# A change to a kernel

A Trainium2 kernel in raw Bass. Each change is traced through the code before it is run; then its result is given, and at the end why.

## The inputs

From the reference program:

~~~python
D_MODEL = 1024
BATCH = 1
SEQ = 1024
DEPTH = 1
DEC_BATCH = 8
DEC_SEQ = 4
PAST_LEN = 1024
PAGE_SIZE = 128
ATT_HEADS = 8
ATT_HEAD_DIM = 64
ATT_QK_W = ATT_HEADS * 2 * ATT_HEAD_DIM
ATT_V_W = ATT_HEADS * 2 * ATT_HEAD_DIM
Q_BLOCK = 128
S5_CH = 16
S5_WIDTH = D_MODEL
S5_GROUPS = S5_WIDTH // S5_CH
S5_STATE = 64
IN_COLS = 2 * ATT_QK_W + ATT_V_W + S5_WIDTH + 2 * D_MODEL
IN_SPLITS = (ATT_QK_W,
             2 * ATT_QK_W,
             2 * ATT_QK_W + ATT_V_W,
             2 * ATT_QK_W + ATT_V_W + S5_WIDTH,
             2 * ATT_QK_W + ATT_V_W + S5_WIDTH + D_MODEL)
PEER_HEADS = 8
PEER_KEY_DIM = 256
PEER_N_KEYS = 128
PEER_N_EXPERTS = PEER_N_KEYS * PEER_N_KEYS
PEER_TOPK = 16
PEER_BLOCK = 128
RMS_EPS = 1e-6
kernel_name = "hybrid_diffattn_s5_peer_step"
~~~

The reference program's inputs, by name, type and shape:

~~~text
x_prompt: float32 [1, 1024, 1024]
x_sample: float32 [8, 4, 1024]
cache_k: float32 [1, 80, 128, 8, 128]
cache_v: float32 [1, 80, 128, 8, 128]
state_s5_re: float32 [1, 8, 64, 64]
state_s5_im: float32 [1, 8, 64, 64]
page_table: int32 [8, 8]
norm_mix_g: float32 [1, 1024]
w_in: float32 [1, 1024, 6144]
lambda_q1: float32 [1, 64]
lambda_k1: float32 [1, 64]
lambda_q2: float32 [1, 64]
lambda_k2: float32 [1, 64]
subln_g: float32 [1, 128]
s5_a_re: float32 [1, 64, 64]
s5_a_im: float32 [1, 64, 64]
s5_log_step: float32 [1, 64]
s5_b_re: float32 [1, 64, 64, 16]
s5_b_im: float32 [1, 64, 64, 16]
s5_c_re: float32 [1, 64, 16, 64]
s5_c_im: float32 [1, 64, 16, 64]
s5_d: float32 [1, 64, 16]
w_glu: float32 [1, 1024, 1024]
b_glu: float32 [1, 1024]
w_proj_att: float32 [1, 1024, 1024]
w_proj_s5: float32 [1, 1024, 1024]
w_out: float32 [1, 1024, 1024]
norm_ffn_g: float32 [1, 1024]
peer_w_query: float32 [1, 1024, 2048]
peer_sub_keys: float32 [1, 8, 2, 128, 128]
peer_u: float32 [1, 16384, 1024]
peer_v: float32 [1, 16384, 1024]
norm_final_g: float32 [1024]
~~~

## The kernel

This version passes the check below. Parts that the changes do not touch are left out, as marked.

~~~python
from contextlib import ExitStack
import math
import numpy as np
import concourse.bass as bass
from concourse import mybir
F32 = mybir.dt.float32
U32 = mybir.dt.uint32
I32 = mybir.dt.int32
ALU = mybir.AluOpType
ACT = mybir.ActivationFunctionType
AX = mybir.AxisListType
P = 128
D = 1024
KC = D // P
SEQ = 1024
NSEQ, NNEW = 8, 4
NS = NSEQ * NNEW
T = SEQ + NS
TT = SEQ // P
NC3 = 3
CW = T // NC3
H = 8
HD = 64
G, PS5, CH = 64, 64, 16
GP = G // 2
ST8 = 8
NCH = SEQ // ST8
PAGES = 8
PH, PK, TOPK = 8, 128, 16
# ... lines 30 to 39 left out
def hybrid_step(nc, dr, out):
    root = ExitStack()
    with root:
        def sem(name):
            return root.enter_context(nc.semaphore(name))
# ... lines 45 to 53 left out
        arena = sbuf(root, "arena", [P, ARENA])
        def lay(at, shape, dt=F32):
            n = int(np.prod(shape))
            assert at + n <= ARENA, (at, shape)
            flat = arena[:, at:at + n]
            if dt != F32:
                flat = flat.bitcast(dt)
            names = [f"d{i}" for i in range(len(shape))]
            if len(shape) == 1:
                return flat
            return flat.rearrange(f"p ({' '.join(names)}) -> p {' '.join(names)}",
                                  **{m: s for m, s in zip(names[1:], shape[1:])})
        NUG = P + NSEQ
        AT_CL, AT_TOE, AT_WS, AT_HS, AT_HH, AT_H0, AT_KS, AT_PW, AT_UG = np.cumsum(
            [0, GP * 2 * 9 * CH, G * P, G * P + 512, 2 * GP * NSEQ, 2 * GP * (NCH + 1), 2 * GP * NSEQ,
             G * P, 9 * 2 * GP]).tolist()
        hT = lay(AT_UG, [KC, T])
        xt = lay(0, [TT + 1, D])
        junk = lay(AT_HH + 2 * D, [D])
        lamv = lay(AT_HH + 3 * D, [4, HD])
        junk2 = lay(AT_HH + 4 * D, [2, HD])
        lam = lay(AT_HH + 5 * D, [4])
        ss = lay(AT_HH + 5 * D + 4, [TT + 1])
        ident_in, const_in, lam_in = sem("ident_in"), sem("const_in"), sem("lam_in")
        x_in = [sem(f"x_in{k}") for k in range(TT + 1)]
        ss_zero, sq_done, ms_done, rt_done, rc_done = sem("ss_zero"), sem("sq_done"), sem("ms_done"), sem("rt_done"), sem("rc_done")
        xa_done, xv_done, xT_done, hT_done = sem("xa_done"), sem("xv_done"), sem("xT_done"), sem("hT_done")
        lam_v, lam_a = sem("lam_v"), sem("lam_a")
# ... lines 82 to 84 left out
        with nc.Block() as block:
# ... lines 86 to 133 left out
            def _(dve):
# ... lines 135 to 144 left out
                for n, (a, b) in enumerate(NORM_GROUPS):
                    dve.wait_ge(sq_done, b)
                    nc.vector.tensor_scalar(ss[:, a:b], ss[:, a:b], 1.0 / D, EPS, ALU.mult, ALU.add).then_inc(ms_done, 1)
# ... lines 148 to 159 left out
                for b in range(2):
                    last = nc.vector.tensor_tensor_reduce(junk2[:, b, :], lamv[:, 2 * b, :], lamv[:, 2 * b + 1, :], 1.0, 0.0,
                                                          ALU.mult, ALU.add, lam[:, b:b + 1])
                last.then_inc(lam_v, 1)
                dve.wait_ge(lam_a, 1)
                nc.vector.tensor_tensor(neg_lam[:, 0:1], lam[:, 3:4], lam[:, 2:3], ALU.subtract).then_inc(lam_v, 1)
                dve.wait_ge(lam_v, 2)
                nc.vector.tensor_scalar(neg_lam[:, 1:2], neg_lam[:, 0:1], -LAM_INIT, None, ALU.add).then_inc(lam_v, 1)
                dve.wait_ge(lam_v, 3)
                nc.vector.memset(neg_lam[:, 0:1], 1.0)
        cl = lay(AT_CL, [GP, 2, 9, CH])
        m_toe = lay(AT_TOE, [G, P])
        ug = lay(AT_UG, [G, NUG])
        hh = lay(AT_HH, [2, GP, NCH + 1])
# ... lines 174 to 180 stand in the diff
        slab = lay(AT_KS, [2, KC, 512])
        us_tok = lay(AT_HH, [G, NNEW, CH])
        us_st = lay(AT_HH, [D])
        bri = lay(AT_HH + 4096, [2, GP, CH])
        cri = lay(AT_HH + 5120, [2, GP, CH])
        bb = lay(AT_HH + 6144, [2, GP, CH])
        tmp = lay(AT_HH + 7168, [GP, CH])
        sm = lay(AT_HH + 7680, [18, GP])
        d_s5 = lay(AT_HH + 7680 + 15 * GP, [G])
        SUP = 8
        NSUP = NCH // SUP
        pl = lay(AT_WS + G * P, [2, GP, SUP])
        dd = lay(AT_HH + 4096, [G, CH])[0:CH]
        l_im2 = pw[:, 0]
        scr_h = nc.dram_tensor("scr_h", (P, KC * T), F32, kind="Internal").ap()
        par_in, slab_in = sem("par_in"), [sem(f"slab_in{k}") for k in range(2)]
        u_ready, u_free = sem("u_ready"), sem("u_free")
        ug_ready, ug_free = sem("ug_ready"), sem("ug_free")
        par_a, par_v, spill = sem("par_a"), sem("par_v"), sem("spill")
# ... lines 200 to 206 stand in the diff
            mul(re, ar, br, ALU.mult)
            mul(t, ai, bi, ALU.mult)
            mul(re, re, t, ALU.subtract)
            mul(im, ar, bi, ALU.mult)
            mul(t, ai, br, ALU.mult)
            if sign > 0:
                mul(im, im, t, ALU.add)
            else:
                par["n"] += 1
                nc.vector.scalar_tensor_tensor(im, im, -1.0, t, ALU.mult, ALU.subtract).then_inc(par_v, 1)
                dve.wait_ge(par_v, par["n"])
        par = {"n": 0}
        with nc.Block() as block:
            @block.sync
            def _(sp):
                for k in range(2):
                    sp.dma_start(slab[:, k, :, :].rearrange("p a b -> p (a b)"), dr["w_mov"][k]).then_inc(slab_in[k], 16)
                for dst, name in ((sm[:, 0, :], "a_re"), (sm[:, 1, :], "a_im"), (sm[:, 2, :], "log_step"),
                                  (bri.rearrange("p r g c -> p (r g c)"), "b_ri"), (cri.rearrange("p r g c -> p (r g c)"), "c_ri"),
                                  (h0.rearrange("p r g q -> p (r g q)"), "h0"), (d_s5[0:CH, :], "d_s5")):
                    sp.dma_start(dst, dr[name]).then_inc(par_in, 16)
                sp.dma_start(scr_h, hT.rearrange("p c t -> p (c t)")).then_inc(spill, 16)
                sp.wait_ge(u_free, ST8 + 2)
                sp.dma_start(scr_us, us_st[0:NS, :]).then_inc(us_out, 16)
                sp.wait_ge(us_out, 16)
                for t in range(NNEW):
                    sp.dma_start(us_tok[0:NSEQ, :, t, :], scr_us.rearrange("(q t) (g c) -> t q g c", t=NNEW, c=CH)[t]).then_inc(us_in, 16)
# ... lines 234 to 250 stand in the diff
                for k in range(2):
                    pe.wait_ge(slab_in[k], 16)
                    for s in U_STEPS:
                        if n >= 4:
                            pe.wait_ge(u_free, n - 3)
                        rows = P if s < ST8 else NS
                        for kc in range(KC):
                            tok = hT[:, kc, s:SEQ:ST8] if s < ST8 else hT[:, kc, SEQ:T]
                            last = nc.tensor.matmul(ps[0:rows, n % 4, :], tok, slab[:, k, kc, :],
# ... lines 260 to 263 left out
                for q in range(G // 4):
# ... lines 265 to 270 left out
                    last.then_inc(ug_ready, 1)
                pe.wait_ge(cl_ready, 1)
                for q in range(G // 8):
                    if q >= 2:
                        pe.wait_ge(k_free, 2 * (q - 1))
                    for j in range(4):
                        gp = 4 * q + j
                        for ri in range(2):
                            for par_ in range(2):
                                half = slice(64 * par_, 64 * par_ + 64)
                                last = nc.tensor.matmul(ps[0:CH, 2 * (q % 2) + par_, j * P:(j + 1) * P],
                                                        bb[half, ri, gp, :], cl[half, gp, ri, 0:ST8, :],
                                                        start=(ri == 0), stop=(ri == 1))
                    last.then_inc(k_ready, 1)
                pe.wait_ge(us_in, 16 * NNEW)
                for g in range(G):
                    last = nc.tensor.matmul(ps[64:P, 7, g * NSEQ:(g + 1) * NSEQ], us_tok[0:NSEQ, g].rearrange("q t c -> q (t c)"),
                                            ident[0:NSEQ, 0:NSEQ], start=True, stop=True)
                last.then_inc(ug_ready, 1)
            @block.scalar
            def _(act):
# ... lines 292 to 299 left out
                for k in range(2):
                    for s in U_STEPS:
                        act.wait_ge(u_ready, n + 1)
                        gs_ = slice(G // 2 * k, G // 2 * (k + 1))
                        rows = P if s < ST8 else NS
                        dst = u_tok[:, gs_, s, :] if s < ST8 else us_st[0:NS, 512 * k:512 * (k + 1)].rearrange("p (g c) -> p g c", c=CH)
                        nc.scalar.activation(dst, ps[0:rows, n % 4, :].rearrange("p (g c) -> p g c", c=CH), ACT.Copy).then_inc(u_free, 1)
                        n += 1
                for q in range(G // 4):
                    act.wait_ge(ug_ready, q + 1)
                    if q == 0:
                        act.wait_ge(spill, 16)
                    nc.scalar.activation(ug[:, 4 * q:4 * q + 4, 0:P], ps[:, 4 + q % 3, :].rearrange("p (g t) -> p g t", g=4),
                                         ACT.Copy).then_inc(ug_free, 1)
# ... lines 314 to 320 stand in the diff
                nc.scalar.activation(ug[64:P, :, P:NUG], ps[64:P, 7, :].rearrange("p (g q) -> p g q", g=G), ACT.Copy).then_inc(ug_free, 1)
            @block.vector
            def _(dve):
                def op(ins):
                    par["n"] += 1
                    ins.then_inc(par_v, 1)
                    dve.wait_ge(par_v, par["n"])
                def mul(o, a, b, how):
                    op(nc.vector.tensor_tensor(o, a, b, how))
                a_re, a_im, dt_, mag, ang, r2, q2 = (sm[:, 0, :], sm[:, 1, :], sm[:, 3, :], sm[:, 4, :], sm[:, 5, :],
# ... lines 331 to 335 left out
                for j in range(2):
                    op(nc.vector.tensor_scalar(q2[:, j, :], ang, 1 / (2 * math.pi), 0.25 * j, ALU.mult, ALU.add))
                op(nc.vector.tensor_scalar(q2, q2, ROUND, None, ALU.add))
                op(nc.vector.tensor_scalar(q2, q2, -ROUND, None, ALU.add))
                for j in range(2):
                    op(nc.vector.scalar_tensor_tensor(r2[:, j, :], q2[:, j, :], -TWO_PI[0], ang, ALU.mult, ALU.add))
                for part in TWO_PI[1:]:
                    op(nc.vector.scalar_tensor_tensor(r2, q2, -part, r2, ALU.mult, ALU.add))
                op(nc.vector.tensor_scalar(r2[:, 1, :], r2[:, 1, :], math.pi / 2, None, ALU.add))
# ... lines 345 to 354 left out
                op(nc.vector.tensor_scalar(t1, pw[:, 1, 0, :], -1.0, None, ALU.add))
                mul(den, a_re, a_re, ALU.mult)
                mul(t0, a_im, a_im, ALU.mult)
                mul(den, den, t0, ALU.add)
# ... lines 359 to 361 left out
                mul(f_re, f_re, t0, ALU.add)
# ... lines 363 to 367 left out
                wide = lambda a: a.unsqueeze(2).broadcast_to([P, GP, CH])
# ... lines 369 to 372 left out
                nc.vector.memset(t0, 0.0).then_inc(cl_ready, 1)
                nc.vector.tensor_tensor(dd, ident[0:CH, 0:CH].unsqueeze(1).broadcast_to([CH, G, CH]),
                                        d_s5[0:CH].unsqueeze(2).broadcast_to([CH, G, CH]), ALU.mult).then_inc(k_d, 1)
                for s in range(ST8):
                    complex_step(dve, mul, wk[:, :, 0, s, :], wk[:, :, 1, s, :], bb[:, 0], bb[:, 1],
                                 wide(pw[:, 7 - s, 0, :]), wide(pw[:, 7 - s, 1, :]), 1, tmp)
                op(nc.vector.tensor_scalar(l_im2[:, 0, :], pw[:, 8, 1, :], -1.0, None, ALU.mult))
                op(nc.vector.tensor_copy(l_im2[:, 1, :], pw[:, 8, 1, :]))
                for r in range(2):
                    op(nc.vector.tensor_copy(pl[:, r, :, 0], pw[:, 8, r, :]))
# ... lines 383 to 391 stand in the diff
        ta, tb = lay(AT_KS + 1536, [2, GP]), lay(AT_KS + 1600, [2, GP])
        wT_ready, wT_free, se_ready, se_free = (sem(n) for n in ("wT_ready", "wT_free", "se_ready", "se_free"))
        sp_out, ss_out, rec, hh_zero = sem("sp_out"), sem("ss_out"), sem("rec"), sem("hh_zero")
        hsup = hh[:, :, :, 1:NCH + 1].rearrange("p r g (s j) -> p r g s j", j=SUP)
        N_LOCAL = 3 * (GP // BG) * (SUP - 1)
        N_CARRIED = N_LOCAL + 4 * (NSUP - 1)
        N_LATE = N_CARRIED + 4 * (GP // BL)
        zs_tok = lay(AT_WS, [NNEW, D])
        late = [lay(AT_WS + NNEW * D + j * BL * NSUP * SUP, [BL, NSUP - 1, SUP - 1]) for j in range(4)]
        z_st = lay(AT_WS + NNEW * D, [2, SEQ])
        t8 = lay(AT_WS + G * P, [GP, NSEQ])
        zs_st = lay(AT_WS + G * P + 256, [KC, NS])
        y_ready, y_free, z_ready, z_free = sem("y_ready"), sem("y_free"), sem("z_ready"), sem("z_free")
# ... lines 405 to 410 stand in the diff
        with nc.Block() as block:
            @block.tensor
            def _(pe):
                def transposes(gp):
                    if gp >= 2:
                        pe.wait_ge(wT_free, gp - 1)
                    for ri in range(2):
                        last = nc.tensor.transpose(ps[:, gp % 2, ri * P:(ri + 1) * P], wk[:, gp, ri], ident[:, :])
                    last.then_inc(wT_ready, 1)
                transposes(0)
                for gp in range(GP):
                    if gp + 1 < GP:
                        transposes(gp + 1)
                    pe.wait_ge(wT_free, gp + 1)
                    if gp >= 2:
                        pe.wait_ge(se_free, gp - 1)
                    for ri in range(2):
                        for par_ in range(2):
                            half = slice(64 * par_, 64 * par_ + 64)
# ... lines 430 to 435 stand in the diff
                    for j in range(8):
                        gp = 8 * q + j
                        o = [ps[0:NSEQ, 4 + 2 * (q % 2) + par_, j * 64:(j + 1) * 64] for par_ in range(2)]
                        for par_ in range(2):
                            nc.tensor.matmul(o[par_], ug[:, 2 * gp + par_, P:NUG], m_toe[:, 2 * gp + par_, 64:P], start=True, stop=False)
                        for ri in range(2):
                            for par_ in range(2):
                                half = slice(64 * par_, 64 * par_ + 64)
                                last = nc.tensor.matmul(o[par_], h0[half, ri, gp, :], cl[half, gp, ri, 1:1 + NNEW, :],
                                                        start=False, stop=(ri == 1))
                    last.then_inc(y_ready, 1)
                pe.wait_ge(y_free, 2 * NYS)
                for c in range(KC):
                    for t in range(NNEW):
                        last = nc.tensor.transpose(ps[:, 4, (c * NNEW + t) * NSEQ:(c * NNEW + t + 1) * NSEQ],
                                                   zs_tok[0:NSEQ, t, c * P:(c + 1) * P], ident[0:NSEQ, 0:NSEQ])
                last.then_inc(zs_ready, 1)
            @block.scalar
            def _(act):
                zs_g = zs_tok.rearrange("p t (g c) -> p t g c", c=CH)
# ... lines 456 to 468 left out
                for q in range(G // 16):
                    act.wait_ge(y_ready, q + 1)
                    for par_ in range(2):
                        for t in range(NNEW):
                            last = nc.scalar.activation(
                                zs_g[0:NSEQ, t, 16 * q + par_:16 * q + 16:2],
                                ps[0:NSEQ, 4 + 2 * (q % 2) + par_, :].rearrange("p (g t c) -> p t g c", g=8, t=NNEW)[:, t],
# ... lines 476 to 478 left out
            def _(dve):
                nc.vector.memset(hh[:, :, :, 0:1], 0.0).then_inc(hh_zero, 1)
                n = 0
                for b in range(GP // BG):
# ... lines 483 to 487 left out
                    for j in range(1, SUP):
# ... lines 489 to 496 left out
                        for r in range(2):
                            last = nc.vector.tensor_tensor(sa[:, r], sa[:, r], sb[:, r], ALU.add)
                        last.then_inc(rec, 1)
                        dve.wait_ge(rec, n + 2)
                        for r in range(2):
                            last = nc.vector.tensor_tensor(nxt[:, r], nxt[:, r], sa[:, r], ALU.add)
# ... lines 503 to 508 left out
                for s in range(1, NSUP):
# ... lines 510 to 515 left out
                    nc.vector.tensor_tensor(nxt, nxt, ta, ALU.add).then_inc(rec, 1)
                    dve.wait_ge(rec, m + 2)
                    nc.vector.tensor_tensor(nxt[:, 0, :], nxt[:, 0, :], tb[:, 0, :], ALU.subtract).then_inc(rec, 1)
                    nc.vector.tensor_tensor(nxt[:, 1, :], nxt[:, 1, :], tb[:, 1, :], ALU.add).then_inc(rec, 1)
# ... lines 520 to 523 left out
            def _(sp):
                sp.wait_ge(rec, N_CARRIED)
                sp.dma_start(out["s5_prompt"], hh[:, :, :, NCH:NCH + 1], allow_slow_non_contiguous=True).then_inc(sp_out, 16)
        AT_Z, AT_S5O, AT_H, AT_MT, AT_WB, AT_GATE = 0, 8448, 11776, 15104, 18432, 21504
# ... lines 528 to 551 left out
        wbuf = [lay(AT_WB + D * k, [D]) for k in range(NWB)]
        gate = lay(AT_GATE, [2, 512])
        w_in = [sem(f"w_in{k}") for k in range(NWB)]
        names = ("acc_ready", "fa", "fv", "gl_used", "prod", "hz_in", "vs_in", "v_ready", "v_free")
        acc_ready, fa, fv, gl_used, prod, hz_in, vs_in, v_ready, v_free = (sem(n) for n in names)
        v_out = [sem(f"v_out{k}") for k in range(2)]
# ... lines 558 to 572 left out
        def load_hT(sp, c):
            lo, hi = chunk_cols(c)
            sp.dma_start(lay(AT_H, [KC, hi - lo]), h_all[:, :, lo:hi]).then_inc(hz_in, 16)
        def load_zT(sp, c):
            lo, hi = chunk_cols(c)
            sp.dma_start(lay(AT_Z, [KC, hi - lo]), z_all[:, :, lo:hi]).then_inc(hz_in, 16)
        with nc.Block() as block:
            @block.sync
            def _(sp):
                sp.wait_ge(rec, N_LATE + 8)
                sp.dma_start(out["s5_sample"], hs.rearrange("p r g q -> p (r g q)")).then_inc(ss_out, 16)
                sp.wait_ge(zs_free, 1)
                sp.dma_start(z_all[:, :, SEQ:T], zs_st).then_inc(zs_out, 16)
                for c in range(KC):
                    sp.wait_ge(z_free, 2 * c + 2)
                    sp.dma_start(z_all[:, c, 0:SEQ], z_st[:, c % 2, :]).then_inc(z_out[c % 2], 16)
                    if c == KC - 3:
                        sp.wait_ge(yp_ready, KC)
# ... lines 591 to 602 stand in the diff
                    pe.wait_ge(yp_free, 2 * c + 2)
                    if c == 0:
                        pe.wait_ge(zs_free, 1)
                    if c >= 2:
                        pe.wait_ge(z_free, 2 * (c - 1))
                    for b in range(2):
                        bank = 4 + 2 * (c % 2) + b
                        for s in range(4):
                            last = nc.tensor.transpose(ps[:, bank, s * P:(s + 1) * P], z_tok[:, 4 * b + s, c * P:(c + 1) * P], ident[:, :])
                        last.then_inc(z_ready, 1)
                for q in range(KC):
                    if q >= 2:
                        pe.wait_ge(yp_free, 2 * (q - 1))
                    pe.wait_ge(rec, N_CARRIED + 4 * (4 * q // BL + 1))
                    for j in range(4):
                        gp = 4 * q + j
                        o = [ps[:, 2 * (q % 2) + par_, j * P:(j + 1) * P] for par_ in range(2)]
                        for par_ in range(2):
                            nc.tensor.matmul(o[par_], ug[:, 2 * gp + par_, 0:P], m_toe[:, 2 * gp + par_, :], start=True, stop=False)
                        for ri in range(2):
                            for par_ in range(2):
                                half = slice(64 * par_, 64 * par_ + 64)
                                last = nc.tensor.matmul(o[par_], hh[half, ri, gp, 0:NCH], cl[half, gp, ri, 1:9, :],
                                                        start=False, stop=(ri == 1))
                    last.then_inc(yp_ready, 1)
# ... lines 628 to 631 left out
            def _(act):
                z_g = z_tok.rearrange("p t (g c) -> p t g c", c=CH)
                for q in range(KC):
                    act.wait_ge(yp_ready, q + 1)
                    for par_ in range(2):
                        for t in range(ST8):
                            last = nc.scalar.activation(
                                z_g[:, t, 8 * q + par_:8 * q + 8:2],
                                ps[:, 2 * (q % 2) + par_, :].rearrange("p (g t c) -> p t g c", g=4, t=ST8)[:, t], ACT.Gelu)
                        last.then_inc(yp_free, 1)
            @block.vector
            def _(dve):
                m = N_CARRIED
                for b in range(GP // BL):
# ... lines 646 to 655 left out
                    nc.vector.tensor_tensor(to[0], to[0], late[0], ALU.add)
                    nc.vector.tensor_tensor(to[1], to[1], late[1], ALU.add).then_inc(rec, 1)
                    dve.wait_ge(rec, m + 2)
                    nc.vector.tensor_tensor(to[0], to[0], late[2], ALU.subtract).then_inc(rec, 1)
                    nc.vector.tensor_tensor(to[1], to[1], late[3], ALU.add).then_inc(rec, 1)
                    m += 4
                assert m == N_LATE
                wide = lambda a: a.unsqueeze(2).broadcast_to([P, GP, NSEQ])
                for dst, src, lam_, how in ((0, 0, 0, ALU.add), (0, 1, 1, ALU.subtract), (1, 0, 1, ALU.add), (1, 1, 0, ALU.add)):
                    dve.wait_ge(rec, m)
                    nc.vector.tensor_tensor(t8, h0[:, src], wide(pw[:, NNEW, lam_, :]), ALU.mult).then_inc(rec, 1)
                    dve.wait_ge(rec, m + 1)
                    nc.vector.tensor_tensor(hs[:, dst], hs[:, dst], t8, how).then_inc(rec, 1)
                    m += 2
                dve.wait_ge(zs_ready, 1)
                nc.vector.tensor_copy(zs_st.rearrange("p c (q t) -> p c t q", t=NNEW),
                                      ps[:, 4, 0:KC * NS].rearrange("p (c t q) -> p c t q", c=KC, t=NNEW)).then_inc(zs_free, 1)
# ... lines 673 to 682 stand in the diff
        scr_s = nc.dram_tensor("scr_s", (NB, P, 2 * PH * PK), F32, kind="Internal").ap()
        scr_o = nc.dram_tensor("scr_o", (NS, D), F32, kind="Internal").ap()
        A = 27268
        def take(shape, dt=F32):
            nonlocal A
            at, A = A, A + int(np.prod(shape))
            return lay(at, shape, dt)
        RING, AHEAD, KCH = 8, 6, 15
        HEADS = TT * PH + 2
        SLOTS = HEADS * TOPK
# ... lines 693 to 695 left out
        ring = [take([2 * D]) for _ in range(RING)]
        h2r, accr, g_fin = take([2, D]), take([2, D]), take([D])
# ... lines 698 to 706 left out
        y_junk = take([D // 2], F32)
# ... lines 708 to 710 left out
        (pc_in, tk_v, tk_done, ex_d, gt_v, dots, gelu_d, wgt_d, diag_d, v_dve, v_pe,
         acc_out, y_sq, y_ms, y_rt, y_rc, y_done) = (sem(n) for n in names)
        row_in = [sem(f"row_in{k}") for k in range(RING)]
        sc_in = [sem(f"sc_in{k}") for k in range(4)]
        h2_in, x1_in, y_out = ([sem(f"{n}{k}") for k in range(2)] for n in ("h2_in", "x1_in", "y_out"))
# ... lines 716 to 764 left out
        def load_h2(pool, b):
# ... lines 766 to 770 left out
            else:
                for q in range(P // NS):
                    pool.dma_start(h2r[q * NS:(q + 1) * NS, b % 2, :], scr_h2[SEQ:T, :]).then_inc(h2_in[b % 2], 16)
# ... lines 774 to 789 left out
        def pool_step(pool, p):
            if p == -1:
                pool.dma_start(iota, dr["iota16"]).then_inc(pc_in, 16)
                pool.dma_start(g_fin, dr["g_fin_row"].broadcast_to([P, D])).then_inc(pc_in, 16)
# ... lines 794 to 812 left out
        def choose(dve, g, part):
# ... lines 814 to 836 left out
            if part == 1:
                for k in range(2):
                    v.max_index(idxu[:, k, 8:16], vals[:, k, 8:16], s2t[:, k, :])
                done(v.tensor_tensor(cand, vals[:, 0, :].unsqueeze(2).broadcast_to(wide),
                                     vals[:, 1, :].unsqueeze(1).broadcast_to(wide), ALU.add))
# ... lines 842 to 852 left out
            if part == 4:
# ... lines 854 to 860 left out
                done(v.tensor_reduce(e12.rearrange("p a b -> p (a b)"), hot.rearrange("p k a b -> p (k a) b"), AX.X, ALU.add))
            if part == 5:
                done(v.tensor_scalar(logit[:, g % 4, :], sv, sv[:, 0:1], None, ALU.subtract))
                done(v.tensor_scalar(e12[:, 0, :], e12[:, 0, :], float(PK), None, ALU.mult))
                v.tensor_tensor(idx[:, g % 4, :], e12[:, 0, :], e12[:, 1, :], ALU.add).then_inc(tk_done, 1)
# ... lines 866 to 872 left out
        def u_dot(dve, s):
# ... lines 874 to 880 left out
            nc.vector.tensor_tensor_reduce(ring[s % RING][:, 0:D], ring[s % RING][:, 0:D], h2r[:, b % 2, :], 1.0, 0.0,
                                           ALU.mult, ALU.add, act_in[:, s % RING:s % RING + 1]).then_inc(dots, 1)
        def v_add(dve, s):
# ... lines 884 to 889 left out
            nc.vector.scalar_tensor_tensor(accr[:, b % 2, :], ring[s % RING][:, D:2 * D], wgt[:, s % RING:s % RING + 1],
                                           accr[:, b % 2, :], ALU.mult, ALU.add).then_inc(v_dve, 1)
        def y_steps_dve(dve, p):
            for b in range(NB):
                rows, tok = block_rows(b)
                y, s = accr[0:rows, b % 2, :], ss8[0:rows]
                if p == end_pair(b) + 1 and b in pe_blocks:
# ... lines 897 to 901 left out
                    nc.vector.tensor_tensor(y, y, ps[0:rows, k:k + 2, :].rearrange("p a n -> p (a n)"), ALU.add).then_inc(acc_out, 1)
                if p == end_pair(b) + 2:
                    dve.wait_ge(y_sq, b + 1)
                    nc.vector.tensor_scalar(s, s, 1.0 / D, EPS, ALU.mult, ALU.add).then_inc(y_ms, 1)
# ... lines 906 to 977 left out
        def pe_step(pe, p):
            if not (0 < p <= PAIRS and on_pe(p - 1)):
                return
            for s in (2 * p - 2, 2 * p - 1):
# ... lines 982 to 989 left out
                for c in range(2):
                    last = nc.tensor.matmul(ps[0:m, 4 * (b % 2) + c, :], diag[:, n % 4, 0:m],
                                            ring[s % RING][:, D + 512 * c:D + 512 * (c + 1)],
# ... lines 993 to 1007 left out
        def peer_pe(pe, upto):
            for p in range(done_pairs["pe"], upto):
                pe_step(pe, p)
            done_pairs["pe"] = max(upto, done_pairs["pe"])
        def share(c, stage, i, n):
            if c == 0:
                return -1
            s = STAGES.index(stage)
            return PAIRS_BEFORE[c] + sum(PAIR_PLAN[c][:s]) + PAIR_PLAN[c][s] * min(i + 1, n) // n
# ... lines 1017 to 1023 stand in the diff
        ex, pT = lay(0, [2, 2, SEQ]), lay(4096, [SEQ // P, P])
        vslot, ko = lay(5120, [2, TT + 1, P]), lay(7424, [2, 4, P])
        kslot, qslot = lay(21504, [2, T]), lay(21504 + 2 * T, [2, 416])
        causal = lay(24448, [P])
        nmax, coef, ssq = lay(24576, [2, 2]), lay(24580, [2, 1]), lay(24584, [2, 3])
        junk_a, osb, lsum = lay(24592, [P]), lay(24720, [2, 3, P]), lay(25488, [4, 2])
        rsum = lay(25496, [4, 2])
        qs, ks = lay(25600, [H, NS]), lay(25856, [H, NS])
        names = ("at_in", "ko_ready", "ko_free", "s_ready", "m_ready", "e_ready", "l_ready", "p_ready",
                 "t_ready", "t_free", "o_ready", "o_free", "ss_ready", "rt_ready", "on_ready", "oT_ready", "oT_free",
                 "qs_ready", "part")
        (at_in, ko_ready, ko_free, s_ready, m_ready, e_ready, l_ready, p_ready, t_ready, t_free,
         o_ready, o_free, ss_ready, rt_ready, on_ready, oT_ready, oT_free, qs_ready, part) = (sem_again(n) for n in names)
        hist_in, vh_in, ko_out, k_out = ([sem_again(f"{n}{k}") for k in range(2)] for n in ("hist_in", "vh_in", "ko_out", "k_out"))
        n_units = 0
# ... lines 1039 to 1057 stand in the diff
                        stat_tile(pe, m0 + j, j % 4, zT, W)
                        peer_pe(pe, share(c, "glu", j, KC))
                @block.scalar
                def _(act):
                    for j in range(KC):
                        peer_act(act, share(c, "glu", j, KC))
                        act.wait_ge(acc_ready, m0 + j + 1)
                        if j >= 2:
                            act.wait_ge(gl_used, gl0 + j - 1)
                        nc.scalar.activation(gate[:, j % 2, 0:W], ps[:, j % 4, 0:W], ACT.Sigmoid,
                                             bias=b_glu[:, j:j + 1]).then_inc(fa, 1)
                @block.vector
                def _(dve):
                    for j in range(KC):
                        peer_dve(dve, share(c, "glu", j, KC))
                        dve.wait_ge(fa, fa0 + j + 1)
                        nc.vector.tensor_tensor(s5oT[:, j, :], zT[:, j, :], gate[:, j % 2, 0:W], ALU.mult).then_inc(gl_used, 1)
                @block.gpsimd
                def _(pool):
                    peer_pool(pool, share(c, "glu", 0, 1))
        def stage_merge(c, stage, fold):
            lo, hi = chunk_cols(c)
            W, m0, fa0, fv0, pr0 = hi - lo, first_tile(c, stage), n_fa, n_fv, c * KC
            hT, mT = lay(AT_H, [KC, W]), lay(AT_MT, [KC, W])
            other = lay(AT_S5O, [KC, W])
            slab, slab_no = lay(AT_Z, [2, KC, 512]), 4 if fold else 2
            with nc.Block(no_gpsimd_drain=True) as block:
# ... lines 1085 to 1089 left out
                        for k in range(2):
                            sp.wait_ge(ko_out[k], 16 * (c + 1) * (H // 2))
                    if c and not fold:
                        for k in range(2):
                            sp.wait_ge(s_out[k], 16 * c * (PH // 2))
                    for j in range(2 * KC):
                        load_tile(sp, m0 + j + NWB)
                        if j in (4, 8):
                            k = j // 8
                            sp.dma_start(slab[:, k].rearrange("p a b -> p (a b)"), dr["w_mov"][slab_no + k]).then_inc(vs_in, 16)
# ... lines 1100 to 1106 stand in the diff
                        if j >= 4 and j % 2:
                            pe.wait_ge(fv, fv0 + j // 2 - 1)
                        stat_tile(pe, m0 + j, j % 4, other if j % 2 else hT, W)
                        if j % 2:
                            peer_pe(pe, share(c, stage, j // 2, KC))
                @block.scalar
                def _(act):
                    for j in range(KC):
                        peer_act(act, share(c, stage, j, KC))
                        act.wait_ge(acc_ready, m0 + 2 * j + 1)
# ... lines 1117 to 1123 left out
                        nc.scalar.activation(gate[:, j % 2, 0:W], ps[:, 2 * j % 4, 0:W], ACT.Sigmoid).then_inc(fa, 1)
                @block.vector
                def _(dve):
                    for j in range(KC):
# ... lines 1128 to 1130 left out
                        g = gate[:, j % 2, 0:W]
                        if not fold:
                            nc.vector.tensor_tensor(mT[:, j, :], ps[:, (2 * j + 1) % 4, 0:W], g, ALU.mult).then_inc(fv, 1)
                        else:
                            nc.vector.tensor_tensor(g, ps[:, (2 * j + 1) % 4, 0:W], g, ALU.mult).then_inc(fv, 1)
                            dve.wait_ge(fv, fv0 + j + 1)
                            nc.vector.tensor_tensor(mT[:, j, :], mT[:, j, :], g, ALU.add).then_inc(prod, 1)
# ... lines 1138 to 1140 left out
        def stage_values(c):
            lo, hi = chunk_cols(c)
            b0, b1 = CHUNKS[c]
            hT, v_slab, vst = lay(AT_H, [KC, hi - lo]), lay(AT_Z, [2, KC, 512]), lay(AT_S5O, [2, D])
# ... lines 1145 to 1182 left out
        def stage_attention(c):
            lo, hi = chunk_cols(c)
            b0, b1 = CHUNKS[c]
            W, m0, fa0, fv0, u0, h0_ = hi - lo, first_tile(c, "att"), n_fa, n_fv, n_units, c * H
            nf = min(b1, TT) - b0
            sampled = b1 == NB
            hT, attT = lay(AT_H, [KC, W]), lay(AT_S5O, [KC, W])
            stores = 2 if sampled else 1
            ko_before, hist_before, k_before = 16 * c * (H // 2), max(0, c - 1) * (H // 2), c * (H // 2)
            with nc.Block(no_gpsimd_drain=True) as block:
                @block.sync
                def _(sp):
# ... lines 1195 to 1200 left out
                    def k_rows_out(h):
# ... lines 1202 to 1204 left out
                        if sampled:
                            sp.dma_start(out["k"][SEQ:T, h * P:(h + 1) * P], ko[0:NS, h % 2, nf, :]).then_inc(ko_out[h % 2], 16)
# ... lines 1207 to 1224 left out
                def _(pe):
                    def k_tile(h):
                        if h:
                            pe.wait_ge(ko_free, h0_ + h)
                        stat_tile(pe, m0 + 2 * h, 7, hT, W)
                    def q_tile(h):
                        pe.wait_ge(fv, fv0 + h + 1)
                        stat_tile(pe, m0 + 2 * h + 1, 7, hT, W)
                    def k_by_token(h):
# ... lines 1234 to 1237 left out
                        if sampled:
                            last = nc.tensor.transpose(ps[0:NS, 7, nf * P:(nf + 1) * P], kslot[:, h % 2, SEQ:T], ident[:, :])
# ... lines 1240 to 1307 left out
                def _(act):
                    def q_in(h):
                        act.wait_ge(acc_ready, m0 + 2 * h + 2)
                        nc.scalar.activation(qslot[:, h % 2, 0:W], ps[:, 7, 0:W], ACT.Copy, scale=HD ** -0.5).then_inc(fa, 1)
# ... lines 1312 to 1369 left out
                def _(dve):
                    def k_in(h):
# ... lines 1372 to 1374 left out
                        nc.vector.tensor_copy(kslot[:, h % 2, lo:hi], ps[:, 7, 0:W]).then_inc(fv, 1)
                    def samples_in(h):
                        dve.wait_ge(fa, fa0 + h + 1)
                        dve.wait_ge(fv, fv0 + h + 1)
                        nc.vector.tensor_copy(qs[:, h, :], qslot[:, h % 2, nf * P:W])
                        nc.vector.tensor_copy(ks[:, h, :], kslot[:, h % 2, SEQ:T]).then_inc(qs_ready, 1)
# ... lines 1381 to 1385 left out
                    def probabilities(h, i):
# ... lines 1387 to 1394 left out
                        nc.vector.scalar_tensor_tensor(e0, e1, coef[:, u % 2, 0:1], e0, ALU.mult, ALU.add).then_inc(p_ready, 1)
# ... lines 1396 to 1399 left out
                    def means(h):
                        dve.wait_ge(part, u0 + (h + 1) * nf)
                        s2 = (1.0 - LAM_INIT) ** 2
                        nc.vector.tensor_scalar(ssq[:, h % 2, 0:nf], ssq[:, h % 2, 0:nf], 1 / (P * s2), EPS / s2, ALU.mult, ALU.add
# ... lines 1404 to 1444 left out
        NK = SEQ + NS
        ROWS = 2 * H * NNEW
        NKB, NVB = 3, 4
        kpg, kT = lay(0, [NKB, D]), lay(3 * D, [2, H, P])
        vpg = [lay(at, [D]) for at in (5120, 6144, 7168, 21504)]
# ... lines 1450 to 1453 left out
        v_new = lay(26112, [D])
        osm, osq = lay(0, [H, P]), lay(D, [H, P])
# ... lines 1456 to 1468 left out
        def stage_sample(c):
# ... lines 1470 to 1472 left out
            with nc.Block(no_gpsimd_drain=True) as block:
                @block.sync
                def _(sp):
# ... lines 1476 to 1479 left out
                    sp.dma_start(v_new[0:NS, :], out["v"][SEQ:T, :]).then_inc(dc_in, 16)
# ... lines 1481 to 1500 left out
                def out_rows(h):
                    return ps[32 * (h % 4):32 * (h % 4) + NNEW, 3 + 4 * (h // 4), 384:512]
                @block.tensor
                def _(pe):
# ... lines 1505 to 1520 left out
                    def page_outputs(m):
# ... lines 1522 to 1525 left out
                        for h in range(H):
                            last = nc.tensor.matmul(out_rows(h), pTs[0:P, p, NNEW * h:NNEW * (h + 1)], vpg[m % NVB][:, h * P:(h + 1) * P],
                                                    start=(p == 0), stop=False, skip_group_check=True)
                        last.then_inc(v_used, 1)
                        if p == PAGES - 1:
                            for h in range(H):
                                last = nc.tensor.matmul(out_rows(h), pTs[0:NS, PAGES, NNEW * h:NNEW * (h + 1)],
# ... lines 1533 to 1535 left out
                    for n in range(N_STEPS):
# ... lines 1537 to 1558 left out
                        if n < N_PAGES and p == PAGES - 1:
                            page_scores(n)
                            for h in range(H):
                                last = nc.tensor.matmul(flat_s[:, SEQ:NK], qpad[:, h * ROWS:(h + 1) * ROWS], ks[:, h, :],
# ... lines 1563 to 1566 left out
                def _(act):
                    def o_store(s):
                        act.wait_ge(on_free, s + 1)
                        for g in range(4):
                            act.dma_start(scr_o[s * NNEW:(s + 1) * NNEW, :].rearrange("r (b g n) -> r g b n", b=2, g=4)[:, g],
                                          o4[32 * g:32 * g + NNEW, :].rearrange("r (b n) -> r b n", b=2)).then_inc(o_out, 16)
# ... lines 1573 to 1594 left out
                def _(dve):
# ... lines 1596 to 1599 left out
                    def values_out(s):
# ... lines 1601 to 1603 left out
                        for g in range(4):
                            rows = slice(32 * g, 32 * g + NNEW)
# ... lines 1606 to 1608 left out
                    diag_q = qpad.rearrange("p (h x) -> p h x", x=ROWS + 2 * NNEW)
# ... lines 1610 to 1613 left out
                    nc.vector.tensor_scalar(t_s[0:ROWS, :], nl, -1.0, 1.0, ALU.mult, ALU.add).then_inc(sgn_v, 1)
                    dve.wait_ge(sgn_v, 1)
                    nc.vector.tensor_scalar(sgn[0:ROWS, :], first_s[0:ROWS, :], t_s[0:ROWS, 0:1], nl, ALU.mult, ALU.add).then_inc(sgn_v, 1)
                    dve.wait_ge(sgn_v, 2)
                    for n in range(N_STEPS):
# ... lines 1619 to 1621 left out
                        if p == 0 and s < NSEQ:
                            if s:
                                dve.wait_ge(sn_ready, s)
                            for b in range(2):
                                half = slice(64 * b, 64 * b + 64)
                                last = nc.vector.tensor_copy(diag_q[half, :, NNEW * b:NNEW * (b + 1)], qs[half, :, s * NNEW:(s + 1) * NNEW])
# ... lines 1628 to 1640 left out
                        if n < N_PAGES and p == PAGES - 1:
                            dve.wait_ge(sn_ready, s + 1)
                            new = flat_s[:, SEQ:NK]
                            nc.vector.tensor_tensor(new, new, causal_new[0:ROWS, s, :], ALU.add).then_inc(sn_masked, 1)
# ... lines 1645 to 1649 left out
            with nc.Block(no_gpsimd_drain=True) as block:
# ... lines 1651 to 1654 left out
                def _(dve):
# ... lines 1656 to 1660 left out
                    nc.vector.tensor_reduce(r, q, AX.X, ALU.add).then_inc(n_v, 1)
                    dve.wait_ge(n_v, 2)
                    nc.vector.tensor_scalar(r, r, 1 / (P * s2), EPS / s2, ALU.mult, ALU.add).then_inc(n_v, 1)
# ... lines 1664 to 1680 left out
        xr, hn = lay(8448, [2, D]), [lay(10496, [D]), lay(11776, [D])]
        hg, g_row, ss6 = lay(12800, [2, D]), lay(21504, [D]), lay(23040, [2])
# ... lines 1683 to 1686 left out
        def stage_out(c):
            lo, hi = chunk_cols(c)
            b0, b1 = CHUNKS[c]
            W = hi - lo
            mT, o_slab, h2T = lay(AT_MT, [KC, W]), lay(AT_Z, [2, KC, 512]), lay(AT_H2T, [KC, W])
            with nc.Block(no_gpsimd_drain=True) as block:
                @block.sync
                def _(sp):
                    if c + 1 < len(CHUNKS):
                        sp.wait_ge(k_out[1], 16 * (c + 1) * (H // 2))
                    sp.dma_start(g_row, dr["g_ffn_row"].broadcast_to([P, D])).then_inc(gr_in, 16)
# ... lines 1698 to 1739 left out
                def _(dve):
                    dve.wait_ge(gr_in, 16 * (c + 1))
                    for b in range(b0, b1):
# ... lines 1743 to 1748 left out
                        nc.vector.tensor_tensor(x1, x1, ps[0:rows, 2 * k:2 * k + 2, :].rearrange("p a n -> p (a n)"),
                                                ALU.add).then_inc(x1_ready, 1)
                        peer_dve(dve, share(c, "out", 3 * (b - b0) + 1, 3 * (b1 - b0)))
                        dve.wait_ge(g_sq, b + 1)
                        nc.vector.tensor_scalar(s, s, 1.0 / D, EPS, ALU.mult, ALU.add).then_inc(g_ms, 1)
# ... lines 1754 to 1792 left out
        def stage_queries(c):
            lo, hi = chunk_cols(c)
            b0, b1 = CHUNKS[c]
            W, m0, fa0, h0_ = hi - lo, first_tile(c, "query"), n_fa, c * PH
            nf = min(b1, TT) - b0
            sampled = b1 == NB
            h2T = lay(AT_H2T, [KC, W])
            out_before = 16 * c * (PH // 2)
            stores = 2 if sampled else 1
            with nc.Block(no_gpsimd_drain=True) as block:
                @block.sync
                def _(sp):
# ... lines 1805 to 1815 left out
                    for h in range(PH):
                        for k in range(2):
                            load_tile(sp, m0 + 2 * h + k + NWB)
                        if h == 2 and c + 1 < len(CHUNKS):
                            load_zT(sp, c + 1)
# ... lines 1821 to 1825 left out
                def _(pe):
# ... lines 1827 to 1841 left out
                    for j in range(2 * PH):
                        if j >= 4:
                            pe.wait_ge(fa, fa0 + j - 3)
                        stat_tile(pe, m0 + j, j % 4, h2T, W)
# ... lines 1846 to 1850 left out
                def _(act):
                    for j in range(2 * PH):
# ... lines 1853 to 1856 left out
                        nc.scalar.activation(qT[:, j % 2, 0:W], ps[:, j % 4, 0:W], ACT.Copy).then_inc(fa, 1)
# ... lines 1858 to 1978 left out
    sp = r["out_s5_prompt"].reshape(128, 2, 32)
# ... lines 1980 to 1988 left out
~~~

## The check

Each version is built for the chip and then run in the instruction-level simulator with its race detector on. The run must end, and the outputs must be finite and agree with the reference within bounds. A version can fail by a data race, a semaphore race, a deadlock, NaN or inf, wrong values, a read of memory that it has not written, or a refusal by the build. The simulator fills memory that was never written with NaN and refuses most reads of bytes that still belong to an earlier tile. The race detector takes semaphore waits and drains, with what follows from them, as order. Queue order serves between TensorE's matmuls and transposes, except in the row-tile case below; on another engine it does not order a compute instruction's write after an earlier compute instruction's read, whatever the distance. It also counts as data races, when nothing orders them, two engines on one PSUM bank and 32-partition quadrant, reads included; two matmuls from different row tiles of one tiling mode into one bank and quadrant; and two Pool instructions in which different Q7 cores both read or both write the same 16 partitions, the cores being counted from each operand's start partition. A wait on an engine's compute instruction covers its earlier compute instructions. Most reads of SBUF or PSUM bytes last written under another tensor's name are refused, padding included.

## Change 1, to the kernel above

~~~diff
--- before.py
+++ after.py
@@ -174,7 +174,7 @@
         hs = lay(AT_HS, [2, GP, NSEQ])
         h0 = lay(AT_H0, [2, GP, NSEQ])
         wk = lay(AT_WS, [GP, 2, ST8, CH])
-        kst = lay(AT_KS, [G, ST8, CH])
+        kst = m_toe[0:CH].rearrange("p g (t c) -> p g t c", c=CH)
         z_tok = lay(AT_KS, [ST8, D])
         pw = lay(AT_PW, [9, 2, GP])
         u_tok = lay(AT_TOE, [G, ST8, CH])
@@ -200,7 +200,7 @@
         scr_us = nc.dram_tensor("scr_us", (NS, D), F32, kind="Internal").ap()
         us_out, us_in = sem("us_out"), sem("us_in")
         k_ready, k_free, k_d, cl_ready = sem("k_ready"), sem("k_free"), sem("k_d"), sem("cl_ready")
-        toe_zero, toe_in = sem("toe_zero"), sem("toe_in")
+        toe_zero, toe_in, low_zero = sem("toe_zero"), sem("toe_in"), sem("low_zero")
         NU = 2 * ST8 + 2
         U_STEPS = (ST8, *range(ST8))
         def complex_step(dve, mul, re, im, ar, ai, br, bi, sign, t):
@@ -234,17 +234,18 @@
                 sp.wait_ge(spill, 16)
                 sp.wait_ge(k_d, 2)
                 sp.wait_ge(toe_zero, 2)
-                for s in range(ST8):
+                for s in range(1, ST8):
                     sp.dma_start(m_toe[s * CH:(s + 1) * CH, :, s * CH:P],
-                                 kst[0:CH, :, 0:ST8 - s, :].rearrange("p g t c -> p g (t c)")).then_inc(toe_in, 16)
-                sp.wait_ge(toe_in, 16 * ST8)
+                                 kst[:, :, 0:ST8 - s, :].rearrange("p g t c -> p g (t c)")).then_inc(toe_in, 16)
             @block.gpsimd
             def _(pool):
                 pool.wait_ge(spill, 16)
                 pool.wait_ge(u_ready, NU)
                 nc.gpsimd.memset(ug[0:64, :, P:NUG], 0.0).then_inc(toe_zero, 1)
                 pool.wait_ge(ug_ready, G // 4)
-                nc.gpsimd.memset(m_toe, 0.0).then_inc(toe_zero, 1)
+                pool.wait_ge(toe_zero, 1)
+                nc.gpsimd.memset(m_toe[32:64], 0.0)
+                nc.gpsimd.memset(m_toe[64:P], 0.0).then_inc(toe_zero, 1)
             @block.tensor
             def _(pe):
                 n = 0
@@ -314,7 +315,8 @@
                 for q in range(G // 8):
                     for par_ in range(2):
                         act.wait_ge(k_ready, q + 1)
-                        nc.scalar.activation(kst[0:CH, 8 * q + par_:8 * q + 8:2].rearrange("p g t c -> p g (t c)"),
+                        act.wait_ge(low_zero, 1)
+                        nc.scalar.activation(m_toe[0:CH, 8 * q + par_:8 * q + 8:2, :],
                                              ps[0:CH, 2 * (q % 2) + par_, :].rearrange("p (g m) -> p g m", g=4),
                                              ACT.Copy).then_inc(k_free, 1)
                 act.wait_ge(ug_ready, G // 4 + 1)
@@ -383,9 +385,11 @@
                 for m in range(1, SUP):
                     complex_step(dve, mul, pl[:, 0, :, m], pl[:, 1, :, m], pl[:, 0, :, m - 1], pl[:, 1, :, m - 1],
                                  pw[:, 8, 0, :], pw[:, 8, 1, :], 1, tmp[:, :, 0])
+                dve.wait_ge(ug_ready, G // 4)
+                nc.vector.memset(m_toe[0:32], 0.0).then_inc(low_zero, 1)
                 dve.wait_ge(k_d, 1)
                 dve.wait_ge(k_free, 2 * (G // 8))
-                nc.vector.tensor_tensor(kst[0:CH, :, 0, :], kst[0:CH, :, 0, :], dd, ALU.add).then_inc(k_d, 1)
+                nc.vector.tensor_tensor(kst[:, :, 0, :], kst[:, :, 0, :], dd, ALU.add).then_inc(k_d, 1)
         st = lay(AT_KS, [2, 2, P])
         BG, BL = GP // 2, GP // 4
         sa, sb = lay(AT_KS + 512, [2, BG, NSUP]), lay(AT_KS + 1024, [2, BG, NSUP])
@@ -405,6 +409,8 @@
         z_out = [sem(f"z_out{k}") for k in range(2)]
         yp_ready, yp_free = sem("yp_ready"), sem("yp_free")
         zs_ready, zs_free, zs_out = sem("zs_ready"), sem("zs_free"), sem("zs_out")
+        AT_Z0 = AT_WS + NNEW * D + 2 * SEQ
+        z_kept = sem("z_kept")
         scr_z = nc.dram_tensor("scr_z", (P, KC * T), F32, kind="Internal").ap()
         z_all = scr_z.rearrange("p (c t) -> p c t", c=KC)
         NYS = G // 16
@@ -430,6 +436,7 @@
                             last = nc.tensor.matmul(ps[half, 2 + gp % 2, ri * NUG:(ri + 1) * NUG], st[:, gp % 2, ri, half],
                                                     ug[:, 2 * gp + par_, :], start=True, stop=True)
                     last.then_inc(se_ready, 1)
+                pe.wait_ge(toe_in, 16 * (ST8 - 1))
                 for q in range(G // 16):
                     if q >= 2:
                         pe.wait_ge(y_free, 2 * (q - 1))
@@ -591,12 +598,6 @@
                         for m in range(NWB):
                             load_tile(sp, m)
                         load_hT(sp, 0)
-                sp.wait_ge(sp_out, 16)
-                sp.wait_ge(ss_out, 16)
-                sp.wait_ge(zs_out, 16)
-                for k in range(2):
-                    sp.wait_ge(z_out[k], 16 * (KC // 2))
-                load_zT(sp, 0)
             @block.tensor
             def _(pe):
                 def turn_z(c):
@@ -673,10 +674,13 @@
                 for c in range(KC):
                     if c >= 2:
                         dve.wait_ge(z_out[c % 2], 16 * (c // 2))
+                        dve.wait_ge(z_kept, c - 1)
                     for b in range(2):
                         dve.wait_ge(z_ready, 2 * c + b + 1)
                         nc.vector.tensor_copy(z_st[:, c % 2].rearrange("p (n s) -> p s n", s=ST8)[:, 4 * b:4 * b + 4],
                                               ps[:, 4 + 2 * (c % 2) + b, :].rearrange("p (s n) -> p s n", s=4)).then_inc(z_free, 1)
+                    dve.wait_ge(z_free, 2 * c + 2)
+                    nc.vector.tensor_copy(lay(AT_Z0 + 2 * P * c, [2 * P]), z_st[:, c % 2, 0:2 * P]).then_inc(z_kept, 1)
         scr_k = nc.dram_tensor("scr_k", (H, P, T), F32, kind="Internal").ap()
         scr_x1 = nc.dram_tensor("scr_x1", (T, D), F32, kind="Internal").ap()
         scr_h2 = nc.dram_tensor("scr_h2", (T, D), F32, kind="Internal").ap()
@@ -1017,7 +1021,7 @@
         spent = [ident_in, const_in, lam_in, *x_in, ss_zero, sq_done, ms_done, rt_done, rc_done, xa_done, xv_done, xT_done, hT_done,
                  lam_v, lam_a, par_in, *slab_in, us_out, us_in, u_ready, u_free, ug_ready, ug_free, par_a, par_v, spill, k_ready, k_free,
                  k_d, cl_ready, toe_zero, toe_in, wT_ready, wT_free, se_ready, se_free, sp_out, ss_out, rec, hh_zero, y_ready, y_free,
-                 yp_ready, yp_free, z_ready, z_free, *z_out, zs_ready, zs_free, zs_out]
+                 yp_ready, yp_free, z_ready, z_free, *z_out, zs_ready, zs_free, zs_out, low_zero, z_kept]
         to_clear = list(spent)
         def sem_again(name):
             return spent.pop() if spent else sem(name)
@@ -1039,19 +1043,24 @@
         def stage_glu(c):
             lo, hi = chunk_cols(c)
             W, m0, fa0, gl0 = hi - lo, first_tile(c, "glu"), n_fa, c * KC
-            zT = lay(AT_Z, [KC, W])
+            zT = lay(AT_Z if c else AT_Z0, [KC, W])
             s5oT = lay(AT_S5O, [KC, W])
             with nc.Block(no_gpsimd_drain=True) as block:
                 @block.sync
                 def _(sp):
                     if c == 0:
+                        sp.wait_ge(sp_out, 16)
+                        sp.wait_ge(ss_out, 16)
+                        sp.wait_ge(zs_out, 16)
+                        for k in range(2):
+                            sp.wait_ge(z_out[k], 16 * (KC // 2))
                         for s in to_clear:
                             sp.sem_clear(s)
                     for j in range(KC):
                         load_tile(sp, m0 + j + NWB)
                 @block.tensor
                 def _(pe):
-                    pe.wait_ge(hz_in, 32 * (c + 1))
+                    pe.wait_ge(hz_in, 16 + 32 * c)
                     for j in range(KC):
                         if j >= 4:
                             pe.wait_ge(fa, fa0 + j - 3)
@@ -1100,7 +1109,7 @@
                 @block.tensor
                 def _(pe):
                     if fold:
-                        pe.wait_ge(hz_in, 32 * (c + 1))
+                        pe.wait_ge(hz_in, 16 + 32 * c)
                     for j in range(2 * KC):
                         if j >= 4 and j % 2 == 0:
                             pe.wait_ge(fa, fa0 + j // 2 - 1)
~~~

### Trace

**Step 1. Inventory.**
- `kst` becomes a view of `m_toe[0:CH]`, leaving AT_KS. New semaphore `low_zero`.
- sync: the toe DMAs run s=1..7, and the closing `toe_in` wait is gone.
- gpsimd: waits `toe_zero` 1, then clears `m_toe[32:64]` and `m_toe[64:P]`.
- scalar: waits `low_zero`, then copies K straight into `m_toe[0:CH]`.
- vector: waits `ug_ready` 16, clears `m_toe[0:32]`, increments `low_zero`. The diagonal add goes to the new `kst`.
- second block: PE waits `toe_in` 112.
- `AT_Z0` and `z_kept`: DVE copies the first 256 columns of each z row to `AT_Z0`.
- third block: sync loses its waits on `sp_out`, `ss_out`, `zs_out`, `z_out` and loses `load_zT(sp, 0)`. The waits move to sync in `stage_glu(0)`.
- `stage_glu` reads zT at `AT_Z0` when c is 0. `hz_in` targets become 16 + 32c. The clear list grows by two.

**Step 2. Addresses, in floats.** CL 0, TOE 9216, WS 17408, HS 26112, HH 26624, H0 34880, KS 35392, PW 43584, UG 44160. `AT_Z0` = 17408 + 4096 + 2048 = 23552.

**Step 3. Do the low rows of m_toe collide with u_tok?** `u_tok` shares AT_TOE. PE's last transposes of it give `ug_ready` 16. DVE waits `ug_ready, G // 4` = 16 before its memset, and scalar waits `low_zero` before writing. For q=0 par 0 the groups are 0,2,4,6, [16,4,128] on both sides; for q=7 par 1 they are 57,59,61,63. DVE's wait on `k_free` 16 orders the diagonal add. Each row is written in full, which replaces the old s=0 DMA.

**Step 4. Can the new wait lock up?** Scalar needs DVE's memset. DVE needs `ug_ready` 16, which precedes the K matmuls on PE and scalar's K copies. PE stalls at q=2 on `k_free` 2, but DVE's printed path to the memset has no wait on `k_free`. No cycle appears.

**Step 5. Pool cores.** Counted from start partition, `ug[0:64]` has core 2 on partitions 32-47, while `m_toe[32:64]` has core 0 there. That would be a core conflict, and `pool.wait_ge(toe_zero, 1)` orders it. The two m_toe memsets touch disjoint partitions. Their spans, 32 from 32 and 64 from 64, look regular.

**Step 6. Toe DMAs.** s=1 writes partitions 16:32, columns 16:128, from `kst[:, :, 0:7]`, 112 columns. s=7 writes 112:128, columns 112:128. Sources are partitions 0:16, so they are disjoint from the destinations. `k_d` 2 follows the DVE memset, and `toe_zero` 2 covers both Pool memsets. Seven DMAs give 112, and PE waits 16·7 before the first matmul on `m_toe` in block two. The block's writes to st, sa and sb at AT_KS no longer meet a DMA source. The later overwrite of AT_TOE by `load_hT` follows `yp_ready`, hence PE's wait.

**Step 7. Does AT_Z0 overlap something live?** The chunk width line is left out; `qslot` 416 and the copies of `2 * P` suggest 256 for chunk 0, so zT would end at 25600. `late` spans 21504 to 25600, but its last readers increment `rec`, and DVE waits `rec` m before the hs loop, ahead of the z copies. `t8` starts at 25600 and `zs_st` at 25856, so neither is touched. `wk` was consumed in block two.

**Step 8. z_kept.** At c=0 the wait `z_free` 2 covers the two copies, then the kept copy increments. At c=2 `z_kept` 1 guards rewriting slot 0; at c=7 `z_kept` 6 guards slot 1. Sound. The final kept copies are ended by the block boundary before PE reads.

**Step 9. hz_in.** `load_hT(0)` gives 16. Chunk 1's two loads bring 48 = 16 + 32, and chunk 2's bring 80. The targets match a full total each time.

**Step 10. The removed waits: who relied on them?** Sync formerly held block three open until `z_out[k]` reached 64. These DMAs read `z_st`, at AT_WS + 4096 = 21504, slot 0 being 21504..22528 and slot 1 22528..23552. In `stage_glu` scalar writes `gate`, laid at `AT_GATE` = 21504, [2, 512], thus 21504..22528. That is exactly z_st slot 0.

**Step 11. Is the c=6 store ordered before the first gate write?** Its source is slot 0, and its completion is the step of `z_out[0]` from 48 to 64. DVE's last wait on that semaphore is at c=6, for 16·3 = 48, which covers only c=4. Only sync waits 64, now inside `stage_glu`:
`sp.wait_ge(z_out[k], 16 * (KC // 2))`.
Scalar in that block waits `acc_ready, m0 + 1` (`peer_act` with share -1 supplies no evident order). PE behind it waits `hz_in` 16 and needs weight tile 0. Both were issued at `c == KC - 3` = 5, before the c=6 store was issued. Tiles loaded after sync's new waits start at `m0 + 0 + NWB`; `wbuf` fills 18432..21504, so NWB is 3, and gate writes j=0 and j=1 need none of them.

**Step 12. Could the block boundary close it?** The Trainium skill says a DMA's data is known to have landed only at its full semaphore count, and that a drain waits for the engine to go idle; it gives no drain that covers an issued DMA's transfer. Scalar's `gate[:, 0, 0:W]` write and the c=6 DMA read of `z_st[:, 0, :]` therefore touch the same bytes with no ordering path.

**Step 13. The other moved waits.** `zs_st` at 25856, `hs` at 26112 and the `hh` column are not written by the printed glu code. s5oT from 8448 up lies over cl and m_toe, already consumed. Semaphore clears follow sync's own waits; the newly added ones ended in earlier blocks.

**Step 14. Weighing.** The Toeplitz half holds up, as do the z_kept copies and the counts. The fault is the wait moved to sync alone while scalar reuses z_st slot 0 as `gate`. The race detector should report it as soon as glu chunk 0 starts, whatever the timing; values may still come out right. No earlier fault was found. The forecast is a data race.

Verdict before the run: it fails with a data race (chance of passing: 9 in 100).

### Result

The version failed with a data race.

~~~text
RaceCondition: Single-core race (core 0)
WRITE(arena) without proper synchronization with prior op READ(arena) that updates None to 64, but this WRITE only waited on None >= 48. The prior op is SDMA packets on HWDGE queue of SP (qSPDynamicHW) engines 0,1,2,3,4,5,6,7,8,9,10,11,12,13,14,15 (#50 on engine 0).
Prior Instruction I-2432 :  SP DMACopy wait:S[z_free]>=14 out=[dt.float32@scr_z_set+6336:[[8448, 128], [1, 1024]]] in=[dt.float32@arena_set+21504:[[52900, 128], [1, 1024]]] queue=qSPDynamicHW mode=Copy oob_is_err=True cce_op=AluOpType.bypass single_packet=False ant_dge_precooked=True  update:S[z_out0]+=16
Current Instruction I-3167 : ACT Activation wait:S[acc_ready]>=1 out=[dt.float32@arena_set+21504:[[52900, 128], [1, 256]]] in=[dt.float32@ps_set:[[4096, 128], [1, 256]], dt.float32@b_glu_set:[[8, 128], [1, 1]], 1, 0] func=ActivationFunctionType.Sigmoid  update:S[fa]++1
~~~

## Trying a fix

Steps 10 to 12 already found this: the sigmoid write I-3167 to `gate` at 21504 meets the c=6 store I-2432 of `z_st` slot 0, known only to 48 on `z_out0`. Order to 64 is needed before scalar enters glu; a scalar wait inside glu would race `sem_clear`, so block three must supply it.

~~~diff
--- before.py
+++ after.py
@@ -599,4 +599,5 @@
                             load_tile(sp, m)
                         load_hT(sp, 0)
+                sp.wait_ge(z_out[0], 16 * (KC // 2))
             @block.tensor
             def _(pe):
~~~

Slot 0 has four stores, so 64 is reachable, and sync's wait at the end of block three precedes every gate write through the block boundary. Slot 1 ends at 23552 and no printed glu write enters it; its wait, with the other moved ones, stays in `stage_glu(0)` ahead of the clears and the next block. No new semaphore is needed. The remaining risk is an unprinted `hz_in` wait, or an early write over `AT_Z0` or over a store still in flight. Chance of passing: 85 in 100.

The patched version passed the check.

The run confirms that sync's wait for 64 at the end of block three orders the c=6 store before `gate`, on the block boundary's strength; the patched version was not run on a chip. It cures the fault. It gives up that store's overlap with glu on all engines, though only scalar needs it. "so block three must supply it" is too strong: scalar could wait inside glu if `z_out` were left out of `spent`.

## Why change 1 failed

The rule is in the message and in the Trainium skill's page on DMA: only the full increment shows that a DMA is done. A block's end does not wait by itself for a DMA that sync issued, such as this store; of such a DMA it carries on only what some engine has waited for.

In the passing kernel sync's wait on `z_out` stood in the earlier block and held its end back. On a chip the stored z could come out wrong, since scalar may overwrite z data before the store has read it (not run).

The trace in hindsight. The forecast was right. Steps 10 and 11 decided it, and both hold. One number is off: the last tile of `late` starts at 24576 and holds 8·15·7 = 840 floats, so `late` ends at 25416 and not at step 7's 25600, which changes nothing in its argument. The message settles step 12's doubt about the block boundary, and its 256-column output confirms the width that step 7 took from "`qslot` 416 and the copies of `2 * P`", the chunk table being left out. Step 9's later totals rest partly on left-out `load_hT` calls, and step 8's "ended by the block boundary" on unprinted block behaviour. The pass of the patched version supports both under this check. Only one fault was named, and no second one showed behind it.

To carry over. When a wait for a DMA's completion moves from one block's end into one engine's stream in the next block, list every access from there on, by any engine or DMA, that writes the DMA's source bytes or reads or writes its destination bytes, and check that each has an ordered path from the full semaphore count.
